# A change to a kernel

A Trainium2 kernel in raw Bass. Each change is traced through the code before it is run; then its result is given, and at the end why.

## The inputs

From the reference program:

~~~python
D_MODEL = 1024
BATCH = 1
SEQ = 512
DEPTH = 2
N_A = DEPTH // 2
N_B = DEPTH - N_A
POOL_WINDOWS = (2, 4, 8, 16)
N_POOL_GROUPS = len(POOL_WINDOWS)
GROUP_CH = D_MODEL // N_POOL_GROUPS
HEAD_DIM = 64
N_Q_HEADS = D_MODEL // HEAD_DIM
N_KV_HEADS = 4
Q_PER_KV = N_Q_HEADS // N_KV_HEADS
WINDOW = 128
BLOCK = 128
ROPE_THETA = 10000.0
ATTN_SCALE = 1.0 / math.sqrt(HEAD_DIM)
NEG_INF = -1e30
D_FF = 2816
CONV_WIDTH = 3
RMS_EPS = 1e-6
DEPTH_2 = 1
PLE_DIM = 256
M_HEADS = 4
M_HEAD_DIM = 128
M_WIDTH = M_HEADS * M_HEAD_DIM
M_CHUNK = 64
A_HEADS = 8
A_KV_GROUPS = 2
A_HEAD_DIM = 64
A_WIDTH = A_HEADS * A_HEAD_DIM
KV_WIDTH = A_KV_GROUPS * A_HEAD_DIM
CMP_BLOCK = 32
CMP_STRIDE = 16
CMP_HIDDEN = 128
SEL_BLOCK = 64
N_SELECT = 16
WINDOW_2 = 512
A_Q_BLOCK = 32
ALIBI_MAX = 8.0
MIX_WIDTH = M_WIDTH + A_WIDTH
IN_WIDTH = 4 * M_WIDTH + 2 * M_HEADS + A_WIDTH + 6 * KV_WIDTH + 3 * A_HEADS
D_FF_2 = 2048
EPS = 1e-6
NEG = -1e30
BIG = 1e30
_drawn_inputs = setup_inputs
def setup_inputs(seed=0):
    out = dict(first_inputs(seed))
    for name, value in second_inputs(seed + 1).items():
        if name != "x":
            out[name + "_2"] = value
    return out
def setup_inputs(seed=0):
    import zlib
    import numpy as np
    out = dict(_drawn_inputs(seed))
    spreads = {}
    factors = {'ffn_conv_b': 3.301,
     'ln1_g_2': 3.012,
     'mlstm_norm_g_2': 6.759,
     'cmp_pos_k_2': 8.0,
     'cmp_pos_v_2': 27.941,
     'cmp_k_w1_2': 3.596,
     'cmp_k_w2_2': 3.654,
     'ln2_g_2': 3.13,
     'conv_b_2': 8.0,
     'ple_norm_g_2': 64.0}
    for name, (base, spread) in spreads.items():
        noise = np.random.default_rng([zlib.crc32(name.encode()), seed]).standard_normal(out[name].shape)
        drawn = base * np.exp(spread * noise) if base else spread * noise
        out[name] = __import__('jax').numpy.asarray(drawn.astype(out[name].dtype))
    for name, factor in factors.items():
        out[name] = (out[name] * factor).astype(out[name].dtype)
    return out
~~~

## The kernel

This version passes the check below. Parts that the changes do not touch are left out, as marked.

~~~python
import math
from contextlib import ExitStack
import numpy as np
import concourse.bass as bass
from concourse import mybir
ALU = mybir.AluOpType
ACT = mybir.ActivationFunctionType
F32 = mybir.dt.float32
F32R = mybir.dt.float32r
I32 = mybir.dt.int32
U32 = mybir.dt.uint32
AX = mybir.AxisListType.X
P = 128
S = 512
D = 1024
KD = 8
# ... lines 17 to 43 left out
def build(nc, A, out):
    with ExitStack() as ctx:
# ... lines 46 to 56 left out
        def sem(name):
            return ctx.enter_context(nc.semaphore(name))
# ... lines 59 to 69 left out
        RB = sb("RB", [P, S])
# ... lines 71 to 75 left out
        psum = ctx.enter_context(nc.psum_tensor("ps", [P, 8, S], F32))
        banks = [psum[:, i, :] for i in range(8)]
        turned = banks[4:] + banks[:4]
# ... lines 79 to 133 left out
        Y = sub("Y", [P, KD, S], 16384)
# ... lines 135 to 175 left out
        s_x = [sem(f"x_in{c}") for c in range(KD)]
        s_cols, s_cols0, s_ident, s_init = sem("cols_in"), sem("first_cols_in"), sem("ident_in"), sem("constants_set")
        s_xt, s_pg = [sem(f"x_tokens_in{n}") for n in range(4)], sem("pool_gain_made")
        s_xq = sem("x_tokens_squared_dve")
        s_raw = [sem(f"piece_in{i}") for i in range(NRAW)]
        s_hi, s_lo = sem("piece_high"), sem("piece_low")
        s_used, s_acc = sem("piece_used"), sem("tile_summed")
        s_hh, s_hl = sem("rhs_high"), sem("rhs_low")
        s_sq, s_sum = sem("x_squared"), sem("squares_added")
        s_bnd = sem("band_summed")
        s_stat, s_var, s_rs = sem("mean_square"), sem("variance"), sem("root")
        s_spread, s_rb, s_gsum = sem("root_spread"), sem("root_kept"), sem("squares_added_gpsimd")
        s_psq, s_pev, s_pea, s_pair, s_merge = (sem(n) for n in ("m_squared", "m_taken", "m_taken_act", "m_paired", "m_merged"))
        s_qsum = sem("closing_squares_added")
        s_psc, s_xd = sem("m_scaled"), sem("x_added")
        s_band, s_z, s_za, s_zd = sem("band_in"), sem("z_summed"), sem("z_taken_act"), sem("z_taken_dve")
        s_u, s_c2, s_c1, s_c0 = sem("u_taken"), sem("conv_two"), sem("conv_one"), sem("conv_zero")
        s_gl, s_pm, s_ah, s_al = sem("gate_made"), sem("gated"), sem("down_high"), sem("down_low")
        s_pos, s_rot, s_sin = sem("positions_in"), sem("angle_steps"), sem("sine_made")
        s_mask, s_tri, s_trig = sem("mask_in"), sem("mask_made"), sem("tables_scaled")
        s_swap = [sem("halves_exchanged0"), sem("halves_exchanged1")]
        s_tq, s_ts, s_tu, s_rd = sem("turn_copied"), sem("turned_sine"), sem("turned_cosine"), sem("turned")
        s_wv, s_wvt_p, s_wvt = sem("v_taken"), sem("v_transposed"), sem("v_tokens")
        s_wqk, s_wpv, s_wsel, s_wsm, s_wex, s_wnm, s_wtr, s_wcp, s_wpa, s_wav, s_wst, s_wsk = (
            sem(n) for n in ("w_scores", "w_before_copied", "w_selected", "w_maxima", "w_exps", "w_scaled",
                             "w_transposed", "w_copied", "w_parted", "w_summed", "w_sums_inverted", "w_sinks_set"))
        s_dist, s_cmp, s_pe2, s_w2, s_w1 = (
            sem(n) for n in ("dist_in", "cmp_in", "pe_in", "w2_in", "w1_in"))
        s_zev, s_blk = sem("z_taken"), sem("blocks_made")
        s_hid, s_gelu, s_cmm, s_kct = sem("hidden"), sem("hidden_gelu"), sem("compressed"), sem("compressed_taken")
        s_vtp, s_vtc = sem("tokens_turned"), sem("tokens_taken")
        s_gtr, s_gsg, s_gst, s_gac = sem("gates_turned"), sem("gates_made"), sem("gate_steps"), sem("gate_steps_act")
        s_gtm, s_gcol, s_gmf = sem("log_gates_turned"), sem("log_gates_taken"), sem("forget_gates_moved")
        s_qk, s_sm, s_ex, s_nm, s_cp0, s_cp1, s_av, s_ob, s_vst = (
            sem(n) for n in ("scores", "maxima", "exps", "scaled", "copied_first", "copied_second",
                             "summed", "out_taken", "vector_steps"))
        s_mo, s_mev, s_mtp, s_mtc = sem("mo_made"), sem("m_taken_z"), sem("values_turned"), sem("values_taken")
        s_mb, s_mnb, s_md, s_me, s_ms, s_mq, s_mm, s_ma = (
            sem(n) for n in ("l_spread", "l_spread_kept", "l_decay", "l_decay_exp", "l_decay_masked", "l_scores",
                             "l_weighted", "l_summed"))
        s_mabs, s_mst, s_mpow, s_mrow, s_mbr, s_mn = (
            sem(n) for n in ("l_den_abs", "l_steps", "l_root", "l_rows_scaled", "l_rows_turned", "l_gated"))
        s_p, s_ph, s_pl = sem("p_in"), sem("p_high"), sem("p_low")
        s_pu, s_psg, s_pgt, s_fsq, s_fsum, s_tail, s_xl, s_y = (
            sem(n) for n in ("gate_taken", "gate_tanh", "gate_times", "final_squared", "final_squares_added",
                             "last_tiles_summed", "x_added_last", "y_made"))
        s_yg, s_out = sem("y_gained"), [sem(f"out{i}") for i in range(2)]
        HELD = 4
        acc_base, used = {}, {}
        n_acc = n_used = 0
        def group(name, g, start, nk, tiles, closing=False):
            nonlocal n_acc, n_used
            acc_base[name, g] = n_acc
            held = HELD if closing else 1
            for n in range(start, start + nk - held):
                n_used += 1
                used[n] = (s_used, n_used)
            n_acc += tiles * (2 if closing else 1)
            for n in range(start + nk - held, start + nk):
                used[n] = (s_acc, n_acc)
        for n in (0, 2):
            used[n] = (s_used, n // 2 + 1)
            used[n + 1] = (s_z, 2 * n + 4)
        n_used = 2
        for l, name in enumerate(("0", "1", "2")):
            for g in range(NG[l]):
                group("in" + name, g, first["in" + name] + 8 * g, 8, 4)
            for g in range(2):
                group("out" + name, g, first["out" + name] + NTILE[l] * g, NTILE[l], 4, l < 2 and g == 1)
            if l == 0:
                group("kv", 0, first["kv"], 8, 4)
                for g in range(2):
                    group("q", g, first["q"] + 8 * g, 8, 4)
# ... lines 249 to 262 left out
        def x_at(v, c, half=1):
# ... lines 264 to 268 left out
        CHAIN_AT = [k + 1 + sum(p <= k for p in (0, 1, 3, 5, 7)) for k in range(12)]
        SPREAD_AT = [n - 2 for n in CHAIN_AT]
        def rhs_at(f, c, half=1):
# ... lines 272 to 277 left out
        def tile_at(q, c, half=1):
# ... lines 279 to 287 left out
        def scaled_at(q, c, half=1):
# ... lines 289 to 346 left out
        def split_high(e, n):
# ... lines 348 to 353 left out
            e.activation(split_in[n][0][:, 0:width], raws[n % NRAW][:, 0:width], ACT.Copy,
# ... lines 355 to 394 left out
        def multiply_late(e, n, outs, j, k):
# ... lines 396 to 406 left out
            if k == LATE - 1:
                e.wait_ge(s_rb, j + 1)
# ... lines 409 to 429 left out
        def spread(e, k, bank):
            e.wait_ge(s_rs, CHAIN_AT[k])
            for b in range(4):
                m = e.matmul(bank[:, b * P:(b + 1) * P], st[:, 4 + b:5 + b].to_broadcast([P, P]), ident[:, :],
                             start=b == 0, stop=True, skip_group_check=True, is_transpose=True)
            m.then_inc(s_spread, 1)
        def keep_root(e, k, bank):
            e.wait_ge(s_spread, SPREAD_AT[k])
            e.activation(RB[:, :], bank[:, :], ACT.Copy).then_inc(s_rb, 1)
# ... lines 439 to 467 left out
        def half_spread(e, q, half):
            e.wait_ge(s_rs, CHAIN_AT[POST_CHAIN[q]] - 1 + half)
            bank, o = half_bank(q, half), 256 - 256 * half
            for b in range(2):
                m = e.matmul(bank[:, o + b * P:o + (b + 1) * P], st[:, 4 + 2 * half + b:5 + 2 * half + b].to_broadcast([P, P]),
                             ident[:, :], start=b == 0, stop=True, skip_group_check=True, is_transpose=True)
            m.then_inc(s_spread, 1)
# ... lines 475 to 483 left out
        L_BANKS = (banks, turned, turned)
        def rhs_high(e, j, c, half=None):
            v, f, gain = RHS[j]
            if f == 4:
                e.wait_ge(*used[first["o"] + 8 + (3 if c < 4 else 7)])
            elif f == 7 and c < EARLY[4]:
                e.wait_ge(*used[first["wo2"] + 8 + c])
            elif c == 0:
                e.wait_ge(*used[BEFORE[f]])
            e.wait_ge(*x_at(v, c, 1 if half is None else half))
            t = slice(0, S) if half is None else slice(256 * half, 256 * half + 256)
            e.activation(Hh[:, c, t], X[:, c, t], ACT.Copy,
                         scale=1.0 if gain is None else col(gain, c)).then_inc(s_hh, 1)
        def rhs_low(e, j, c, half=None):
            v, f, gain = RHS[j]
            e.wait_ge(s_hh, rhs_at(f, c, 1 if half is None else half))
            t = slice(0, S) if half is None else slice(256 * half, 256 * half + 256)
            e.scalar_tensor_tensor(Hl[:, c, t], X[:, c, t], 1.0 if gain is None else col(gain, c),
                                   Hh[:, c, t].bitcast(F32), ALU.mult, ALU.subtract).then_inc(s_hl, 1)
        def rhs_square(e, j, c):
            v, f, gain = RHS[j]
            e.wait_ge(*x_at(v, c))
            e.activation(M[:, c, :], X[:, c, :], ACT.Square, scale=ROOT_D).then_inc(s_sq, 1)
        SUM_BEFORE = {2: (1,), 3: (2, 3), 4: (4,), 5: (5, 6, 7)}
        SUM_BEFORE_LATE = {2: (1, 2), 3: (3,), 4: (4,), 5: (5,), 6: (6, 7)}
        SUM_BEFORE_FIRST = {4: (1,), 5: (5, 3, 6, 7)}
        def sum_at(j, n):
            return 7 * j + n - (2 if j else 0)
        def dve_sums(e, j, k):
            table = SUM_BEFORE_FIRST if j == 0 else SUM_BEFORE if j < 4 else SUM_BEFORE_LATE
            order = [c for i in sorted(table) for c in table[i]]
            for c in table.get(k, ()):
                if j == 0 and c < 5:
                    e.wait_ge(s_gsum, (c + 1) // 2)
                else:
                    e.wait_ge(s_sq, 8 * j + c + 1)
                if c != order[0]:
                    e.wait_ge(s_sum, sum_at(j, order.index(c)))
                if c == order[0]:
                    e.scalar_tensor_tensor(M[:, 0, :], M[:, 0, :], EPS / P, M[:, c, :], ALU.add, ALU.add).then_inc(s_sum, 1)
                else:
                    e.tensor_tensor(M[:, 0, :], M[:, 0, :], M[:, c, :], ALU.add).then_inc(s_sum, 1)
        def gpsimd_sums(e):
            for c in (1, 3):
                e.wait_ge(s_sq, c + 2)
                e.tensor_tensor(M[:, c, :], M[:, c, :], M[:, c + 1, :], ALU.add).then_inc(s_gsum, 1)
        def act_rhs(e, j, k):
            if j < 4:
                if k == 0:
                    for half in range(2):
                        for c in range(3):
                            if half or c > (0 if j == 0 else 1):
                                rhs_high(e, j, c, half)
                            if half == 0 and c == 0:
                                for i in range(1 if j == 0 else 3, 4):
                                    act_take(e, j, i)
                            if j == 0 and 0 < 3 * half + c < 5:
                                split_high(e, 5 + 3 * half + c)
                    rhs_square(e, j, 0)
                elif k < 6:
                    rhs_high(e, j, k + 2)
                    rhs_square(e, j, k)
                    if k == 5:
                        rhs_square(e, j, 6)
                        rhs_square(e, j, 7)
                return
            for c in range(EARLY[j], 4) if k == 0 else range(k + 3, min(k + 4, KD)):
                rhs_high(e, j, c)
            for c in range(2) if k == 0 else range(k + 1, min(k + 2, KD)):
                rhs_square(e, j, c)
        def pe_first_group(e, j, name, nk, outs, free):
            f = RHS[j][1]
            bank = J_BANKS[j][STAT_BANK]
# ... lines 557 to 563 left out
                    wh, wl = split_in[n]
                    o = 0
                    for i, b in enumerate(outs):
                        w = b.shape[0]
                        if k == 0 and half == 0:
                            e.wait_ge(*free[i])
                        if w == GATE_ROWS:
                            c = slice(256 * half, 256 * half + 256)
                            m = multiply_gates(e, b[:, c], n, Hh[:, k, c], Hl[:, k, c], k == 0 and half == 0, False)
                        else:
                            m = multiply_half(e, b, wh[:, o:o + w], wl[:, o:o + w], Hh[:, k, :], Hl[:, k, :], half,
                                              k == 0 and half == 0, False)
                        o += w
                        if half == 0 and (k, i) == ((0, 3) if j == 0 else (1, 2)):
                            half_spread(e, j, 1)
                        if j > 0 and k == 0 and half == 0 and i == 0:
                            e.wait_ge(s_qsum, added_at(j + 1, 0, 0))
                            turn_half(e, j, 1, 0, T[5])
                        if j > 0 and k == 0 and half == 0 and i == 1:
                            e.wait_ge(s_psq, tile_at(j, 7, 1))
                            turn_half(e, j, 1, 1, T[POST_T[j][7]])
                    if half:
                        m.then_inc(s_used, 1)
            for k in range(halved, nk):
                e.wait_ge(s_hl, rhs_at(f, k))
                multiply(e, first[name] + k, outs, Hh[:, k, :], Hl[:, k, :], k, nk, joined=halved > 0,
                         late=free if k == 0 else ())
                if k == (7 if j < 4 else 6):
                    e.wait_ge(s_sum, sum_at(j, 7 if j else 5))
                    turn_squares(e, bank, M[:, 0, :])
                elif k == 7:
                    spread(e, PRE_CHAIN[j], bank)
        POST_GAIN = ("mix_post0", "ffn_post0", "mix_post1", "ffn_post1")
        POST_CHAIN = (1, 3, 5, 7)
        POST_BANK = 4
        POST_T = ((5, 6, 7, 0, 1, 2, 3, 4),) + ((5, 6, 7, 0, 0, 1, 2, 6),) * 3
        def post_gain(q, c):
            return pgain[:, c:c + 1] if q == 0 else col(POST_GAIN[q], c)
        def post_square(e, q, c, bank, done, scale=ROOT_D):
            e.wait_ge(*done)
            if q == 1 and c == 3:
                e.wait_ge(s_sin, 2)
            e.activation(T[POST_T[q][c]], bank[:, :], ACT.Square, scale=scale).then_inc(s_psq, 1)
        def post_take(e, q, c, bank):
            e.wait_ge(s_psq, tile_at(q, c))
            e.tensor_scalar(M[:, c, :], bank[:, :], post_gain(q, c), None, ALU.mult).then_inc(s_pev, 1)
        def post_pair(e, q, c):
            a, b = T[POST_T[q][c]], T[POST_T[q][c + 1]]
            e.tensor_tensor(a, a, b, ALU.add).then_inc(s_pair, 1)
        def post_merge(e, q, c, d, pair, count):
            a, b = T[POST_T[q][c]], T[POST_T[q][d]]
            e.wait_ge(s_pair, pairs_at(q) + pair)
            if count > 1:
                e.wait_ge(s_merge, count - 1)
            e.tensor_tensor(a, a, b, ALU.add).then_inc(s_merge, 1)
        def pe_close(e, q, name, xh, xl, nk):
            n = first[name] + 2 * nk - HELD
# ... lines 621 to 656 left out
        def act_take(e, q, i):
            e.activation(M[:, 4 + i, 256:512], Q_BANKS[q][i][:, 256:512], ACT.Copy,
# ... lines 659 to 684 left out
        def scale_m(e, q, c, half=None):
            if c == 0:
                e.wait_ge(s_spread, SPREAD_AT[POST_CHAIN[q]] - (1 if half == 0 else 0))
# ... lines 688 to 693 left out
        def add_m_dve(e, q, c, half=None):
# ... lines 695 to 770 left out
        def act_pool_mixer(e):
            for c in range(KD):
                e.wait_ge(s_x[c], 16)
                e.activation(Hh[:, c, :], X[:, c, :], ACT.Copy, scale=col("mix_pre0", c)).then_inc(s_hh, 1)
# ... lines 775 to 780 left out
            for n, pair in ((0, 0), (1, 0), (2, 0), (0, 1), (2, 1)):
                e.wait_ge(s_z, 4 * pair + n + 1)
                e.wait_ge(s_rs, 1 if n < 2 else 2)
                e.activation(Z[:, n, pair * 512:pair * 512 + 512], banks[Z_BANK[4 * pair + n]][:, :], ACT.Copy,
# ... lines 785 to 788 left out
            for half in range(2):
# ... lines 790 to 796 left out
                if half == 0:
                    for n in (2, 3):
                        e.activation(M[:, n, :], banks[4 + n][:, :], ACT.Copy, scale=pgain[:, n:n + 1]).then_inc(s_pea, 1)
# ... lines 800 to 803 left out
        def dve_pool_mixer(e):
# ... lines 805 to 818 left out
            for n, pair in ((3, 0), (1, 1), (3, 1)):
                e.wait_ge(s_z, 4 * pair + n + 1)
                e.wait_ge(s_rs, 1 if n < 2 else 2)
                e.tensor_scalar(Z[:, n, pair * 512:pair * 512 + 512], banks[Z_BANK[4 * pair + n]][:, :],
# ... lines 823 to 928 left out
        def act_after(e, l, g, k):
# ... lines 930 to 940 left out
            elif k == 5:
                for i in range(2):
                    e.wait_ge(s_pm, A0[l] + 2 * g + i + 1)
                    e.activation(AH[l][:, 2 * g + i, :], T[4 + i], ACT.Copy).then_inc(s_ah, 1)
        def dve_take(e, l, g):
            for i in range(4):
                e.wait_ge(*summed(f"in{l}", g, i))
                if g == 0 and i == 0:
                    e.wait_ge(s_rb, FFN_J[l] + 1)
                if l == 2 and g > 0 and i > 1:
                    e.wait_ge(s_pm, A0[l] + 2 * g - 2 + i - 1)
                e.tensor_tensor(T[i], L_BANKS[l][4 * (g % 2) + i][:, :], RB[:, :], ALU.mult).then_inc(s_u, 1)
# ... lines 953 to 976 left out
        def pe_ffn(e, l):
            j, q, G, nt = FFN_J[l], FFN_Q[l], NG[l], NTILE[l]
            name, out = f"in{l}", f"out{l}"
            for g in range(G):
# ... lines 981 to 984 left out
                for k in range(8):
# ... lines 986 to 989 left out
                    else:
                        multiply(e, first[name] + 8 * g + k, outs, Hh[:, k, :], Hl[:, k, :], k, 8,
                                 late=[(s_rb, j + 1)] if k == 0 and g == 1 else ())
# ... lines 993 to 1063 left out
                    if l == 0 and h == 0:
                        dve_rotation(e, k)
                if l < 2 and h == 1:
                    dve_close(e, q + 1)
                    continue
                for i in range(4):
                    b = L_BANKS[l][4 * ((G + h) % 2) + i]
                    if l < 2:
                        post_take(e, q + 1, i, b)
                        if i % 2:
                            post_pair(e, q + 1, i - 1)
                    else:
                        add_tile(e, 6, 4 * h + i, b, summed("out2", h, i))
        def add_tile(e, v, c, bank, done):
            e.wait_ge(*done)
            e.tensor_tensor(X[:, c, :], bank[:, :], X[:, c, :], ALU.add).then_inc(s_xd, 1)
        def dve_summed_rhs(e, j, k):
            for c in range(EARLY[j], 4) if k == 0 else range(k + 3, min(k + 4, KD)):
                rhs_low(e, j, c)
            dve_sums(e, j, k)
            if k == 7:
                variance(e, PRE_CHAIN[j], J_BANKS[j][STAT_BANK])
        def gpsimd_ffn(e, l):
            j, q, G = FFN_J[l], FFN_Q[l], NG[l]
            if l < 2:
                for half in range(2):
                    half_root(e, q, half)
            if l == 0:
                gpsimd_sums(e)
            root(e, PRE_CHAIN[j])
            for g in range(G):
                gpsimd_after(e, l, g)
            if l < 2:
                post_merge(e, q + 1, 0, 2, 2, MERGES[q + 1])
        def act_rotation(e, k):
            if k == 7:
                e.wait_ge(s_al, FT)
                e.dma_start(T[0].bitcast(I32), A["pos"]).then_inc(s_pos, 16)
            elif k in (13, 18):
                n = (13, 18).index(k)
                e.wait_ge(s_rot, 10 + 8 * n)
                e.activation(T[4 - n], T[0], ACT.Sin).then_inc(s_sin, 1)
        def dve_rotation(e, k):
            pos, ang, turns = T[0], T[1], T[2]
            if k == 9:
                e.wait_ge(s_pos, 16)
                e.tensor_copy(turns, pos.bitcast(I32)).then_inc(s_rot, 1)
                e.wait_ge(s_rot, 1)
                e.tensor_scalar(ang, turns, col("invf", 0), None, ALU.mult).then_inc(s_rot, 1)
            elif k in (10, 15):
                n = (10, 15).index(k)
                turn, done = 0.25 * n, 2 + 8 * n
                e.wait_ge(s_rot, done)
                e.tensor_scalar(turns, ang, 1.0 / (2 * math.pi), turn, ALU.mult, ALU.add).then_inc(s_rot, 1)
                e.wait_ge(s_rot, done + 1)
                e.tensor_scalar(turns, turns, MAGIC, None, ALU.add).then_inc(s_rot, 1)
                e.wait_ge(s_rot, done + 2)
# ... lines 1121 to 1163 left out
        def act_turn_copy(e, t):
            name, g, tile, b0, m0 = TURN[t]
            for i in range(2):
# ... lines 1167 to 1171 left out
                e.activation(M[:, m0 + i, :], banks[b0 + i][:, :], ACT.Copy).then_inc(s_tq, 1)
        def dve_cosine(e, t):
            m0 = TURN[t][4]
            if t == 0:
                e.wait_ge(s_sin, 2)
                e.tensor_tensor(T[3], T[3], RB[:, :], ALU.mult).then_inc(s_trig, 1)
                e.scalar_tensor_tensor(T[4], T[4], col("side", 0), RB[:, :], ALU.mult, ALU.mult).then_inc(s_trig, 1)
# ... lines 1179 to 1252 left out
        def act_beat(e, b):
            u = b
            if u < 16 and u % 4:
# ... lines 1256 to 1258 left out
                e.activation(wSb[u % NW][:, :, 0:P],
                             psum[:, 4:6, :].rearrange("p b (j c) -> p (b j) c", j=2)[:, :, 0:P],
                             ACT.Copy).then_inc(s_wpv, 1)
            act_exps(e, b - 1)
            u = b - 2
            if 0 <= u < 16:
# ... lines 1265 to 1267 left out
                e.activation(wPT[u % NW][:, :, :], banks[6][:, :].rearrange("p (j c) -> p j c", j=4),
                             ACT.Copy).then_inc(s_wcp, 1)
            u = b - 3
            if 0 <= u < 16:
# ... lines 1272 to 1275 left out
                e.activation(Hh[:, 2 * p:2 * p + 2, n * P:(n + 1) * P],
                             banks[7][:, 0:256].rearrange("p (c t) -> p c t", c=2), ACT.Copy).then_inc(s_hh, 1)
        def dve_beat(e, b):
            u = b
            if u < 16:
# ... lines 1281 to 1287 left out
                if n == 0:
                    if u >= NW:
                        e.wait_ge(s_wtr, u - NW + 1)
                    e.tensor_tensor(sx[:, :, 0:P], own, wneg[:, :].unsqueeze(1).to_broadcast([P, 4, P]),
                                    ALU.add).then_inc(s_wsel, 1)
                else:
                    e.wait_ge(s_tri, 1)
                    e.wait_ge(s_wpv, parted(u))
                    e.copy_predicated(sx[:, :, 0:P], wtri[:, :].unsqueeze(1).to_broadcast([P, 4, P]),
# ... lines 1297 to 1301 left out
            if 0 <= u < 16:
# ... lines 1303 to 1306 left out
                e.tensor_tensor(sx[:, :, 0:P], sx[:, :, 0:P], sc[:, 8:12].unsqueeze(2).to_broadcast([P, 4, P]),
# ... lines 1308 to 1348 left out
        def act_window(e):
            for what, *i in WIN:
# ... lines 1351 to 1369 left out
                elif what == "vt":
                    for n in range(2):
                        e.wait_ge(s_wvt_p, n + 1)
                        e.activation(wvt[:, :, n * P:(n + 1) * P],
                                     banks[2 + n][:, :].rearrange("p (n c) -> p n c", n=4),
                                     ACT.Copy).then_inc(s_wvt, 1)
                elif what == "beat":
                    act_beat(e, i[0])
        def dve_window(e):
            for what, *i in WIN:
# ... lines 1380 to 1400 left out
                elif what == "v":
                    e.wait_ge(s_rb, 2)
                    for n in range(2):
                        e.wait_ge(*summed("kv", 0, 2 + n))
                        e.tensor_tensor(wv[:, n, :], banks[2 + n][:, :], RB[:, :], ALU.mult).then_inc(s_wv, 1)
# ... lines 1406 to 1613 left out
        def act_copies(e, b):
            u = b - 2
            if 0 <= u < NU:
                tb = UNITS[u][1]
                e.wait_ge(s_tr0, u + 1)
                if UNITS[u][0] == "c":
                    r0 = 64 * (tb % 2)
                    e.activation(big[r0:r0 + 64, cmp_plane(tb), :], turned[6][0:64, :], ACT.Copy).then_inc(s_cp0, 1)
                else:
                    if LAST_USE[u] > 0:
                        e.wait_ge(s_av, LAST_USE[u])
                    e.activation(unit_t(u, 0), turned[6][:, 0:blocks_of(u) * P], ACT.Copy).then_inc(s_cp0, 1)
            n = EVENT_OF.get(b - 3, -1)
            if n >= 0 and EVENTS[n][0][-1] == b - 3 and EVENTS[n][3][-1] == 1:
                _, tb, r, ws = EVENTS[n]
                e.wait_ge(s_av, n + 1)
                e.activation(big[:, Q2 + r:Q2 + r + 2, tb * P:(tb + 1) * P],
                             turned[7][:, 0:2 * P].rearrange("p (r q) -> p r q", r=2), ACT.Copy).then_inc(s_ob, 1)
        def dve_unit(e, b, step):
            u = b
            if 0 <= u < NU:
# ... lines 1635 to 1646 left out
                if UNITS[u][0] == "c":
# ... lines 1648 to 1654 left out
                    e.tensor_tensor(pv, pv, cmp_sc(0).unsqueeze(2).to_broadcast([P, 8, 32]), ALU.subtract).then_inc(s_sm, 1)
# ... lines 1656 to 1668 left out
            if 0 <= u < NU:
                e.wait_ge(s_ex, u + 1)
                tb = UNITS[u][1]
                if UNITS[u][0] == "c":
# ... lines 1673 to 1681 left out
                    e.tensor_tensor(pv, pv, cmp_sc(2).unsqueeze(2).to_broadcast([P, 8, 32]), ALU.mult).then_inc(s_nm, 1)
                    step += 3
                else:
# ... lines 1685 to 1700 left out
                    if n > 1:
                        pv = Sb[u % 4].rearrange("p g (x q) -> p (g x) q", q=L)
                        m = e.tensor_tensor(pv, pv, inv.unsqueeze(2).to_broadcast([P, 2 * n, L]), ALU.mult)
# ... lines 1704 to 1723 left out
        def pe_lane_spread(e, h):
            if h > 0:
                e.wait_ge(s_mn, h)
            for n in range(4):
                m = e.matmul(LB[:, n * P:(n + 1) * P], lcol[:, 4 * n + h:4 * n + h + 1].to_broadcast([P, P]), ident[:, :],
# ... lines 1729 to 1770 left out
        def act_lane_spread(e, h):
            e.wait_ge(s_mb, h + 1)
            e.activation(LT[0], LB[:, :], ACT.Copy).then_inc(s_mnb, 1)
        def act_lane(e, h, s):
            if s == 0:
                e.wait_ge(s_mtp, h + 1)
                e.activation(mvt[:, h % 2, :, 0:P], LN[:, :].rearrange("p (n c) -> p n c", n=4), ACT.Copy).then_inc(s_mtc, 1)
# ... lines 1778 to 1833 left out
        def dve_lane_rows(e, h):
# ... lines 1835 to 1838 left out
            e.tensor_tensor(LT[1][:, 0:3 * P].rearrange("p (b c) -> p b c", b=3),
                            LN[:, 0:3 * LD].rearrange("p (b c) -> p b c", b=3)[:, :, 0:P],
                            c1[:, 0:3].unsqueeze(2).to_broadcast([P, 3, P]), ALU.mult)
            e.tensor_scalar(LT[1][:, 3 * P:S], l_rows(3), c1[:, 3:4], None, ALU.mult).then_inc(s_mrow, 1)
        s_mdx, s_mg = sem("l_divisor"), sem("l_gate")
        s_tr0, s_tr1 = sem("transposed_first"), sem("transposed_second")
# ... lines 1845 to 1967 left out
        def act_gates(e, k):
# ... lines 1969 to 1974 left out
            elif k == 4:
                e.wait_ge(s_gtm, 1)
                e.activation(gcol, turned[GATE_BANK][:, 128:144], ACT.Copy).then_inc(s_gcol, 1)
                turned_logs = turned[GATE_BANK][:, 144:288].rearrange("p (n c) -> p n c", n=4)
                e.activation(emc.rearrange("p (n c) -> p n c", n=4), turned_logs[:, :, 0:4], ACT.Exp).then_inc(s_gcol, 1)
                e.activation(lcol.rearrange("p (n c) -> p n c", n=4), turned_logs[:, :, 32:36],
                             ACT.Copy).then_inc(s_gcol, 1)
# ... lines 1982 to 2006 left out
                e.tensor_tensor(zi, zi, zf, ALU.subtract).then_inc(s_gst, 1)
                e.wait_ge(s_gst, 6)
                e.tensor_tensor_scan(lf, zi, zi, 0.0, ALU.max, ALU.max).then_inc(s_gst, 1)
            elif k == 3:
                e.wait_ge(s_gst, 7)
                e.scalar_tensor_tensor(l1, zf, -1.0, lf, ALU.mult, ALU.subtract).then_inc(s_gst, 1)
                e.tensor_scalar(T[7][32:36, :], lf, -1.0, None, ALU.mult).then_inc(s_gst, 1)
                e.wait_ge(s_gsg, 1)
                e.tensor_scalar(gsig[:, 0, 0:24:3], gsig[:, 0, 0:24:3], col("rv", 0), None, ALU.mult).then_inc(s_gst, 1)
        def load_w1(e, n, s_in):
            e.dma_start(w1[n][:, :, :], A["cmp_w1"][n].rearrange("(c p) m -> p c m", p=P)).then_inc(s_in, 16)
        def act_second(e):
            for what, *i in MIX:
                if what in MIX_PIECE and i[1:] != [0]:
                    k = i[0]
                    if what == "z0":
                        act_rhs(e, 3, k)
                    high_ahead(e, MIX_PIECE[what] + k)
                    if what == "w1" and 4 <= k < 4 + EARLY[4]:
                        rhs_high(e, 4, k - 4)
                    if what == "z0" and k == 4:
                        e.wait_ge(*used[first["z"] - 1])
                        e.dma_start(bias[:, :, :].rearrange("p h t -> p (h t)"), const("dist")).then_inc(s_dist, 16)
                        e.dma_start(cb[:, :, :].rearrange("p b c -> p (b c)"), const("cmp")).then_inc(s_cmp, 16)
                        e.dma_start(pe2[:, :, :, :], A["cmp_pe"]).then_inc(s_pe2, 16)
                        e.dma_start(w2[:, :, :], A["cmp_w2"]).then_inc(s_w2, 16)
                    if what == "z0" and k == 7:
                        e.wait_ge(s_sum, sum_at(3, 7))
                        load_w1(e, 0, s_w1)
                    if what == "z1" and k == 0:
                        keep_root(e, PRE_CHAIN[3], J_BANKS[3][STAT_BANK])
                        load_w1(e, 1, s_w2)
                elif what == "cmp" and i[0] == 5:
                    e.wait_ge(s_hid, 1)
                    e.activation(hid[:, :, 0:62],
                                 turned[CMP_BANK][:, 128:256].rearrange("p (i n) -> p i n", i=2)[:, :, 0:62],
                                 ACT.Gelu_apprx_tanh).then_inc(s_gelu, 1)
                elif what == "cmp" and i[0] == 6:
                    for n in range(2):
                        e.wait_ge(s_vtp, n + 1)
                        e.activation(vtok[:, n, :, :], turned[5 + n][:, :].rearrange("p (n c) -> p n c", n=4),
                                     ACT.Copy).then_inc(s_vtc, 1)
                elif what == "gates":
                    act_gates(e, i[0])
                elif what == "logs":
                    act_logs(e)
                elif what == "unit":
                    act_exps_of(e, i[0] - 1)
                elif what == "copy":
                    act_copies(e, i[0])
                elif what == "mo" and i[1] == 0:
                    h = i[0]
                    e.wait_ge(*taken(MO + h))
                    e.activation(big[:, MO + h, :], big[:, MO + h, :], ACT.Tanh, scale=0.5).then_inc(s_mo, 1)
                elif what == "lane_spread":
# ... lines 2062 to 2066 left out
                elif what == "fill":
# ... lines 2068 to 2075 left out
                    e.activation(Hh[:, k, :], big[:, Q2 + k if k < 4 else MQ + k - 4, :], ACT.Copy).then_inc(s_hh, 1)
        def dve_second(e):
            step = 0
            for what, *i in MIX:
# ... lines 2080 to 2094 left out
                elif what == "blocks":
# ... lines 2096 to 2103 left out
                    for hf in range(2):
                        e.tensor_tensor(
                            blk[n][64 * par:64 * par + 64, 8 * hf:8 * hf + 8, 31 * g:31 * g + 31],
                            a0[:, hf:hf + 31, :].rearrange("p n c -> p c n"),
                            pe2[64 * g:64 * g + 64, n, par, 8 * hf:8 * hf + 8].unsqueeze(2).to_broadcast([64, 8, 31]),
# ... lines 2109 to 2122 left out
                elif what == "mtake":
# ... lines 2124 to 2127 left out
                    if at_ < MK:
                        e.scalar_tensor_tensor(big[:, at_, :], b[:, :], 128 ** -0.5, RB[:, :], ALU.mult,
                                               ALU.mult).then_inc(s_mev, 1)
                    else:
                        e.tensor_tensor(big[:, at_, :], b[:, :], RB[:, :], ALU.mult).then_inc(s_mev, 1)
# ... lines 2133 to 2148 left out
                    e.wait_ge(s_mo, h + 1)
                    e.tensor_scalar(big[:, MO + h, :], big[:, MO + h, :], 1.0, col("m_g", h), ALU.add,
                                    ALU.mult).then_inc(s_mg, 1)
                elif what == "fill":
                    c = i[0]
                    k = W_ORDERS[0][c]
                    e.wait_ge(s_hh, rhs_at(6, c))
                    e.tensor_tensor(Hl[:, k, :], big[:, Q2 + k if k < 4 else MQ + k - 4, :], Hh[:, k, :].bitcast(F32),
                                    ALU.subtract).then_inc(s_hl, 1)
        def dve_take_z(e, g):
            for n, at_ in enumerate(Z_TILES[g]):
                b = z_banks(g)[n]
                e.wait_ge(*summed("z", g, n))
                if g == 0 and n == 0:
                    e.wait_ge(s_rb, 4)
                if at_ is None:
                    for t, r0 in ((2, 32), (5, 64)):
                        e.tensor_tensor(T[t][0:32, :], b[r0:r0 + 32, :], RB[r0:r0 + 32, :], ALU.mult).then_inc(s_zev, 1)
                    e.wait_ge(s_zev, 5)
                    e.tensor_tensor(T[2][0:32, :], T[2][0:32, :], T[5][0:32, :], ALU.add).then_inc(s_zev, 1)
                elif at_ < Q2:
                    e.tensor_tensor(big[:, at_, :], b, RB[:, :], ALU.mult).then_inc(s_zev, 1)
                else:
                    e.scalar_tensor_tensor(big[:, at_, :], b, -0.125, RB[:, :], ALU.mult, ALU.mult).then_inc(s_zev, 1)
        def gpsimd_second(e):
            half_root(e, 3, 0)
            half_root(e, 3, 1)
            root(e, PRE_CHAIN[3])
            for what, *i in MIX:
                if what == "lane_exp":
                    gpsimd_lane_exp(e, *i)
                elif what == "lane_root":
                    gpsimd_lane_root(e, *i)
        STAT_F, SPREAD_F = (2, 6), (3, 7)
        LAST_ORDER = [(what, i) for i in range(2) for what in ("pg", "pp")] + [(what, i) for what in ("pg", "pp") for i in (2, 3)]
        def last_tile(e, half, i, what, k, n):
            b = turned[(4 if what == "pp" else 0) + (i % 2 if half else i)]
            xh, xl = (Hh, Hl) if what == "pg" else (p_hi, p_lo)
            h, l = (x[:, i * P:(i + 1) * P] for x in split_in[n])
            return multiply_half(e, b, h, l, xh[:, k, :], xl[:, k, :], half, k == 0,
                                 k == (7 if what == "pg" else 1))
        def mean_of_last(e, half):
            c = slice(256 * half, 256 * half + 256)
            bank = turned[STAT_F[half]]
            e.wait_ge(s_fsum, 7 if half == 0 else 9)
            for part in (FT_SQ[0], FT_SQ[6], FT_SQ[7])[:1 + 2 * half]:
                if part is not FT_SQ[0]:
                    e.wait_ge(s_fsq, 11 if part is FT_SQ[6] else 12)
                for b in range(2):
                    m = e.matmul(bank[:, b:b + 1], part[:, 256 * half + b * P:256 * half + (b + 1) * P], mean[:, 0:1],
                                 start=part is FT_SQ[0] and b == 0, stop=True, skip_group_check=True)
            m.then_inc(s_stat, 1)
        def spread_of_last(e, half):
            e.wait_ge(s_rs, CHAIN_AT[11] + half)
            o = 256 * half
            for b in range(2):
                m = e.matmul(turned[SPREAD_F[half]][:, o + b * P:o + (b + 1) * P],
                             st[:, 4 + 2 * half + b:5 + 2 * half + b].to_broadcast([P, P]), ident[:, :], start=b == 0,
                             stop=True, skip_group_check=True, is_transpose=True)
            m.then_inc(s_spread, 1)
        def pe_ple(e):
            pe_first_group(e, 5, ("pg", 0), 8, [turned[n][:, :] for n in range(4)], [x_at(6, c) for c in range(4)])
            e.wait_ge(s_pl, 1)
            for k in range(2):
                multiply(e, first["pp", 0] + k, [turned[4 + n][:, :] for n in range(4)], p_hi[:, k, :],
                         p_lo[:, k, :], k, 2, late=[(s_rb, 6)] if k == 0 else ())
            for what, nk, took in (("pg", 8, s_pu), ("pp", 2, s_pgt)):
# ... lines 2216 to 2224 left out
            for what, i in LAST_ORDER:
                nk, took = (8, s_pu) if what == "pg" else (2, s_pgt)
# ... lines 2227 to 2237 left out
        def act_ple(e):
            e.wait_ge(*used[first["pg", 0] - 1])
            e.dma_start(p_raw[:, :, :], A["pT"].rearrange("(c p) t -> p c t", p=P)).then_inc(s_p, 16)
            for k in range(8):
                act_rhs(e, 5, k)
                high_ahead(e, first["pg", 0] + k)
                if k == 3:
                    e.wait_ge(s_p, 16)
                    e.activation(p_hi[:, :, :], p_raw[:, :, :], ACT.Copy, scale=0.5).then_inc(s_ph, 1)
            keep_root(e, PRE_CHAIN[5], turned[STAT_BANK])
            for i in range(4):
                e.wait_ge(s_pu, i + 1)
                e.activation(T[i], T[i], ACT.Tanh, scale=0.5).then_inc(s_psg, 1)
            for k in range(2):
                high_ahead(e, first["pp", 0] + k)
            for k in range(8):
                high_ahead(e, first["pg", 1] + k)
            for c in range(4):
                e.wait_ge(*x_at(7, c))
                e.activation(FT_SQ[c], X[:, c, :], ACT.Square).then_inc(s_fsq, 1)
            for half in range(2):
                c = slice(256 * half, 256 * half + 256)
                for i in range(4):
                    e.wait_ge(s_pu, 4 + 4 * half + i + 1)
                    e.activation(T[i][:, c], T[i][:, c], ACT.Tanh, scale=0.5).then_inc(s_psg, 1)
                    if half:
                        for n in ((4, 5), (6, 7), (), ())[i]:
                            gain_y(e, n, 0)
                    if half and i < 2:
                        last_square(e, i, 1)
                for n in ((4, 5) if half else (0, 1)):
                    gain_y(e, n, half)
                for i in range(2 * half, 4):
                    last_square(e, i, half)
                for n in ((6, 7) if half else (2, 3)):
                    gain_y(e, n, half)
            e.wait_ge(s_y, 8)
            e.dma_start(out.rearrange("(c p) t -> p c t", p=P)[:, 6, 256:512], Y[:, 6, 256:512]).then_inc(s_out[1], 16)
        def gain_y(e, n, half):
            c = slice(256 * half, 256 * half + 256) if n > 3 else slice(0, S)
            e.activation(Y[:, n, c], X[:, n, c], ACT.Copy, scale=col("final_g", n)).then_inc(s_yg, 1)
        def last_square(e, i, half):
            c = slice(256 * half, 256 * half + 256)
            e.wait_ge(s_xl, 4 * half + i + 1)
            e.activation(FT_SQ[4 + i][:, c], X[:, 4 + i, c], ACT.Square).then_inc(s_fsq, 1)
        def last_gate(e, i, half):
            c = slice(256 * half, 256 * half + 256)
            e.wait_ge(s_tail, 8 + LAST_ORDER.index(("pg", i)) + 1 if half else i + 1)
            b = turned[i % 2 if half else i]
            e.tensor_tensor(T[i][:, c], b[:, c], RB[:, c], ALU.mult).then_inc(s_pu, 1)
        def last_product(e, i, half):
            c = slice(256 * half, 256 * half + 256)
            n = 4 + 4 * half + i
            e.wait_ge(s_tail, 8 + LAST_ORDER.index(("pp", i)) + 1 if half else 4 + i + 1)
            e.wait_ge(s_psg, n + 1)
            b = turned[4 + (i % 2 if half else i)]
            e.scalar_tensor_tensor(T[i][:, c], T[i][:, c], 1.0, b[:, c], ALU.add, ALU.mult).then_inc(s_pgt, 1)
            e.wait_ge(s_pgt, n + 1)
            e.tensor_tensor(X[:, 4 + i, c], X[:, 4 + i, c], T[i][:, c], ALU.add).then_inc(s_xl, 1)
        def last_sum(e, i, half):
            c = slice(256 * half, 256 * half + 256)
            e.wait_ge(s_fsq, 4 + 4 * half + i + 1)
            e.wait_ge(s_fsum, 3 + 4 * half + i)
            e.tensor_tensor(FT_SQ[0][:, c], FT_SQ[0][:, c], FT_SQ[4 + i][:, c], ALU.add).then_inc(s_fsum, 1)
# ... lines 2302 to 2305 left out
        def make_y(e, pair, half):
            t = slice(256 * half, 256 * half + 256)
            if pair == 0:
                e.wait_ge(s_spread, SPREAD_AT[11] + half)
            e.wait_ge(s_yg, 2 * pair + 2 + (4 if half and pair > 1 else 0))
            y = Y[:, 2 * pair:2 * pair + 2, t]
            e.tensor_tensor(y, y, turned[SPREAD_F[half]][:, t].unsqueeze(1).to_broadcast([P, 2, 256]),
                            ALU.mult).then_inc(s_y, 1)
        def dve_ple(e):
# ... lines 2315 to 2321 left out
            for i in range(4):
                e.wait_ge(*summed(("pg"), 0, i))
                if i == 0:
                    e.wait_ge(s_rb, 6)
                e.tensor_tensor(T[i], turned[i][:, :], RB[:, :], ALU.mult).then_inc(s_pu, 1)
# ... lines 2327 to 2335 left out
                e.wait_ge(s_pgt, i + 1)
                e.tensor_tensor(X[:, i, :], X[:, i, :], T[i], ALU.add).then_inc(s_xd, 1)
            for i in range(1, 4):
                e.wait_ge(s_fsq, i + 1)
                if i > 1:
                    e.wait_ge(s_fsum, i - 1)
                e.tensor_tensor(FT_SQ[0], FT_SQ[0], FT_SQ[i], ALU.add).then_inc(s_fsum, 1)
            for i in range(4):
                last_gate(e, i, 0)
            for i in range(4):
                last_product(e, i, 0)
            for i in range(4):
                last_sum(e, i, 0)
            last_gate(e, 0, 1)
            last_product(e, 0, 1)
            last_sum(e, 0, 1)
            last_gate(e, 1, 1)
            last_variance(e, 0)
            last_product(e, 1, 1)
            last_sum(e, 1, 1)
            last_gate(e, 2, 1)
            for pair in range(3):
                make_y(e, pair, 0)
            last_gate(e, 3, 1)
            last_product(e, 2, 1)
            last_product(e, 3, 1)
            make_y(e, 3, 0)
            last_variance(e, 1)
            for pair in range(4):
                make_y(e, pair, 1)
        def gpsimd_ple(e):
            root(e, PRE_CHAIN[5])
            for half in range(2):
                o = 2 * half
                e.wait_ge(s_var, CHAIN_AT[11] + half)
                e.tensor_tensor(st[:, 4 + o:6 + o], st[:, o:o + 2], st[:, 128:130], ALU.pow).then_inc(s_rs, 1)
        def sp_store(e):
            o3 = out.rearrange("(c p) t -> p c t", p=P)
            for half in range(2):
                t = slice(256 * half, 256 * half + 256)
                for i in range(4 - half):
                    e.wait_ge(s_y, 4 * half + i + 1)
                    e.dma_start(o3[:, 2 * i:2 * i + 2, t], Y[:, 2 * i:2 * i + 2, t]).then_inc(s_out[half], 16)
            e.wait_ge(s_y, 8)
            e.dma_start(o3[:, 7, 256:512], Y[:, 7, 256:512]).then_inc(s_out[1], 16)
            e.wait_ge(s_out[0], 64)
            e.wait_ge(s_out[1], 80)
        with nc.Block() as block:
            @block.sync
            def _(e):
                sp_load(e)
                sp_store(e)
            @block.tensor
            def _(e):
                pe_pool_mixer(e)
                pe_ffn(e, 0)
                pe_window(e)
                pe_ffn(e, 1)
                pe_second(e)
                pe_ffn(e, 2)
                pe_ple(e)
            @block.vector
            def _(e):
                dve_pool_mixer(e)
                dve_ffn(e, 0)
                dve_window(e)
                dve_ffn(e, 1)
                dve_second(e)
                dve_ffn(e, 2)
                dve_ple(e)
            @block.scalar
            def _(e):
# ... lines 2408 to 2547 left out
~~~

## The check

Each version is built for the chip and then run in the instruction-level simulator with its race detector on. The run must end, and the outputs must be finite and agree with the reference within bounds. A version can fail by a data race, a semaphore race, a deadlock, NaN or inf, wrong values, a read of memory that it has not written, or a refusal by the build. The simulator fills memory that was never written with NaN and refuses most reads of bytes that still belong to an earlier tile.

## Change 1, to the kernel above

~~~diff
--- before.py
+++ after.py
@@ -219,6 +219,7 @@
         s_pu, s_psg, s_pgt, s_fsq, s_fsum, s_tail, s_xl, s_y = (
             sem(n) for n in ("gate_taken", "gate_tanh", "gate_times", "final_squared", "final_squares_added",
                              "last_tiles_summed", "x_added_last", "y_made"))
+        s_yp = sem("y_made_gpsimd")
         s_yg, s_out = sem("y_gained"), [sem(f"out{i}") for i in range(2)]
         HELD = 4
         acc_base, used = {}, {}
@@ -2271,7 +2272,10 @@
                     last_square(e, i, half)
                 for n in ((6, 7) if half else (2, 3)):
                     gain_y(e, n, half)
-            e.wait_ge(s_y, 8)
+            e.wait_ge(s_spread, SPREAD_AT[11] + 1)
+            e.wait_ge(s_pu, 12)
+            e.activation(RB[:, 256:512], turned[SPREAD_F[1]][:, 256:512], ACT.Copy).then_inc(s_rb, 1)
+            e.wait_ge(s_y, 7)
             e.dma_start(out.rearrange("(c p) t -> p c t", p=P)[:, 6, 256:512], Y[:, 6, 256:512]).then_inc(s_out[1], 16)
         def gain_y(e, n, half):
             c = slice(256 * half, 256 * half + 256) if n > 3 else slice(0, S)
@@ -2361,7 +2365,7 @@
             last_product(e, 3, 1)
             make_y(e, 3, 0)
             last_variance(e, 1)
-            for pair in range(4):
+            for pair in (0, 2, 3):
                 make_y(e, pair, 1)
         def gpsimd_ple(e):
             root(e, PRE_CHAIN[5])
@@ -2369,14 +2373,21 @@
                 o = 2 * half
                 e.wait_ge(s_var, CHAIN_AT[11] + half)
                 e.tensor_tensor(st[:, 4 + o:6 + o], st[:, o:o + 2], st[:, 128:130], ALU.pow).then_inc(s_rs, 1)
+            e.wait_ge(s_rb, 7)
+            e.wait_ge(s_yg, 4)
+            y = Y[:, 2:4, 256:512]
+            e.tensor_tensor(y, y, RB[:, 256:512].unsqueeze(1).to_broadcast([P, 2, 256]), ALU.mult).then_inc(s_yp, 1)
         def sp_store(e):
             o3 = out.rearrange("(c p) t -> p c t", p=P)
             for half in range(2):
                 t = slice(256 * half, 256 * half + 256)
-                for i in range(4 - half):
-                    e.wait_ge(s_y, 4 * half + i + 1)
+                for i in (0, 2, 1) if half else range(4):
+                    if half and i == 1:
+                        e.wait_ge(s_yp, 1)
+                    else:
+                        e.wait_ge(s_y, 4 * half + i + (0 if half and i else 1))
                     e.dma_start(o3[:, 2 * i:2 * i + 2, t], Y[:, 2 * i:2 * i + 2, t]).then_inc(s_out[half], 16)
-            e.wait_ge(s_y, 8)
+            e.wait_ge(s_y, 7)
             e.dma_start(o3[:, 7, 256:512], Y[:, 7, 256:512]).then_inc(s_out[1], 16)
             e.wait_ge(s_out[0], 64)
             e.wait_ge(s_out[1], 80)
~~~

### Trace

1. The diff, hunk by hunk.
   - A new semaphore `s_yp` ("y_made_gpsimd").
   - `act_ple`: the closing `wait_ge(s_y, 8)` becomes waits on `s_spread` and `s_pu`, an ACT copy of `turned[SPREAD_F[1]][:, 256:512]` into `RB[:, 256:512]` incrementing `s_rb`, then `wait_ge(s_y, 7)` before the row 6 store.
   - `dve_ple`: the second half runs `make_y` for pairs 0, 2, 3 only.
   - `gpsimd_ple`: waits on `s_rb` 7 and `s_yg` 4, then multiplies `Y[:, 2:4, 256:512]` by `RB`, incrementing `s_yp`.
   - `sp_store`: second-half order 0, 2, 1, with changed thresholds; the last wait falls from 8 to 7.

2. `s_yp` has one increment, on GpSimd, and one wait, `e.wait_ge(s_yp, 1)` on SP. No other engine raises it, so that wait has one meaning.

3. Counts on `s_y`. First half: pairs 0, 1, 2, then 3, giving 1 to 4. Second half: pair 0 gives 5, pair 2 gives 6, pair 3 gives 7. In `sp_store` with half 1, i=0 waits 4+0+1 = 5; i=2 waits 4+2+0 = 6; i=1 waits on `s_yp`. Rows 6 and 7 wait for 7, which is pair 3. Each store names the increment that made its rows. No wait for 8 remains in the printed lines, so this count cannot hang.

4. Counts on `s_out[1]`. SP stores pairs 0, 2, 1 and row 7, and ACT stores row 6: five DMAs of 16 make 80, as `e.wait_ge(s_out[1], 80)` asks. `s_out[0]` keeps four, or 64.

5. Counts on `s_yg`. ACT in its first half raises 1 and 2 for n=0, 1 and 3 and 4 for n=2, 3, each over all 512 columns, because `gain_y` slices by half only for n > 3. The GpSimd wait at 4 therefore covers `Y[:, 2:4, 256:512]`. The DVE write of pair 1 in half 0 touches columns 0 to 255 only. The writers of Y are disjoint or ordered here.

6. Counts on `s_spread`. `CHAIN_AT[11]` is 12 + 5 = 17 and `SPREAD_AT[11]` is 15. `spread_of_last` raises 15 for half 0 and 16 for half 1. The ACT wait at `SPREAD_AT[11] + 1` is 16, so the two PE transposes into columns 256 to 511 have been completed before ACT reads. The bank is `turned[7]`, that is `banks[3]`.

7. Is `RB[:, 256:512]` still wanted when ACT overwrites it? Printed final-phase readers are the four `T[i]` takes (`s_pu` 1 to 4), `last_gate` half 0 (5 to 8) and half 1 (9 to 12). `last_gate(e, 3, 1)` is the twelfth, and the ACT wait is `s_pu` 12. `last_product` and `make_y` do not read RB. The overwrite is ordered.

8. Does `s_rb` 7 mean the new copy? `keep_root` raises it once for each of the six roots, and `dve_ple` waits for 6 as the last. The new ACT copy makes 7, from the same engine. Any other increment would be in left-out lines; the printed ones agree on six.

9. Legality of the GpSimd operation: both inputs and the output are F32 in SBUF, with RB broadcast over the pair dimension. The Trainium skill's PSUM page says GpSimd cannot touch PSUM, and this instruction does not; the route through RB serves that rule. The pipeline of ACT copy, `s_rb`, GpSimd, `s_yp`, SP store has a completion wait at each link.

10. Could a cycle form? ACT needs `s_spread` 16, which needs PE, which needs `s_rs` 18 from GpSimd; GpSimd makes that increment before its new `s_rb` wait. DVE's remaining steps do not wait on `s_yp` or `s_rb` 7. No cycle appears.

11. Who else reads `banks[3]` around the copy? `make_y` on DVE takes `turned[SPREAD_F[half]][:, t].unsqueeze(1)`. For half 1 that is `turned[7][:, 256:512]`, exactly the operand of the new ACT copy, on all 128 partitions. Is anything ordering ACT's read against DVE's? DVE's pair 0 waits for `s_spread` 16 and `s_yg` 4; pair 2 waits for `s_yg` 10; pair 3 for `s_yg` 12. All twelve `s_yg` increments precede the new copy on ACT, so none of them tells of its end. ACT in turn waits for `s_spread` 16 and `s_pu` 12, both before DVE's second-half `make_y`; its `s_y` 7 wait comes after the copy.

12. Do the two overlap in time? `s_pu` 12 comes from `last_gate(e, 3, 1)`, ahead of `last_product(e, 2, 1)`, `last_product(e, 3, 1)` and `last_variance(e, 1)` on DVE. The half 1 mean itself waits for `s_fsq` 12, so ACT's last square is finished, and only short `gain_y` copies remain on ACT while the statistics go through PE, DVE, GpSimd and PE again. Both engines then most likely stand at the same `s_spread` 16 and start together: ACT streams 256 columns while DVE streams pair 0, then pairs 2 and 3, from the same bank.

13. Is read against read harmless? The Trainium skill's PSUM page says no: any two different engines on one bank and quadrant at once raise `PSUM_COLLISION`, ScalarE read with VectorE read included, and the colliding readers mostly get wrong data. Before the change, DVE alone read this spread bank in the second half. `post_take` waiting on ACT's `s_psq` before reading the same bank fits that discipline.

14. Forecast weighed: counts, RB reuse, Y ownership and stores all close. What stays open is the pair of unordered reads of `banks[3]` by ACT's new copy and DVE's `make_y`, released by one semaphore value. The expected first failure is a PSUM bank conflict in the race detector; the residual doubt is whether two reads are counted as a conflict there.

Verdict before the run: it fails with a data race (chance of passing: 30 in 100).

### Result

The version failed with a data race.

~~~text
PsumBankConflict: PSUM bank conflict (core 0): DVE READ(ps) and the earlier Activation READ(ps) both use PSUM bank 3, partitions 0-31, and nothing orders them: the earlier instruction is Activation instruction #1260 and engine DVE is only synchronized with Activation instructions through #1257.
Prior Instruction I-16236 : ACT Activation wait:S[gate_taken]>=12 out=[dt.float32@RB_67_set+256:[[512, 128], [1, 256]]] in=[dt.float32@ps_set+1792:[[4096, 128], [1, 256]], 0, 1, 0] func=ActivationFunctionType.Copy  update:S[root_kept]++1
Current Instruction I-13252 : DVE TensorTensor wait:S[y_gained]>=2 out=[dt.float32@Y_219_set+256:[[4096, 128], [512, 2], [1, 256]]] in=[dt.float32@Y_219_set+256:[[4096, 128], [512, 2], [1, 256]], dt.float32@ps_set+1792:[[4096, 128], [0, 2], [1, 256]]] op=AluOpType.mult  update:S[y_made]++1
~~~

## Trying a fix

Step 11 found it: Activation #1260 copies `ps` bank 3, while DVE, ordered only through #1257, reads it for pair 0. That instruction waits `y_gained` 2, not step 11's 4. DVE needs the copy's `root_kept` increment; pair 0's wait also covers pairs 2 and 3.

~~~diff
--- before.py
+++ after.py
@@ -2312,4 +2312,6 @@
             if pair == 0:
                 e.wait_ge(s_spread, SPREAD_AT[11] + half)
+                if half:
+                    e.wait_ge(s_rb, 7)
             e.wait_ge(s_yg, 2 * pair + 2 + (4 if half and pair > 1 else 0))
             y = Y[:, 2 * pair:2 * pair + 2, t]
~~~

The seventh `s_rb` increment is the copy's own completion, so all second-half DVE reads of bank 3 follow it. The copy needs `s_spread` 16 and `s_pu` 12, both reached without a second-half `make_y`, and ACT waits for `s_y` 7 only afterwards, so no cycle forms. GpSimd still makes pair 1. A left-out user of `s_rb`, `RB` or Y's bytes could still expose a second fault, but the printed lines show none. Chance of passing: 92 in 100.

The patched version passed the check.

The run confirms that one `s_rb` wait in `make_y` cures the fault in the simulator; the patched version was not run on a chip. GpSimd keeps pair 1. What is given up is DVE's start on pair 0 at `s_spread` 16: it now waits for ACT's copy as well. Raising ACT's `e.wait_ge(s_y, 7)` above the copy, in place of the patch's wait, would order the reads the other way, with GpSimd then held until pair 3; it was not tried. Both waits together would deadlock.

## Why change 1 failed

The rule is in the Trainium skill's PSUM page: two engines on one bank and quadrant at once collide, ScalarE read with VectorE read included, and colliding readers mostly get wrong data. Before the change DVE alone read that spread bank in the second half, so its wait on PE's transposes was enough. The values could come out wrong on a chip whenever the two reads overlap; this was not run there.

The trace in hindsight. Steps 11 to 13 decided it. Step 11 has one false number: "pair 0 waits for `s_spread` 16 and `s_yg` 4". `make_y` gives 2 * 0 + 2 = 2; 4 is pair 1's value. Its 10 and 12 for pairs 2 and 3 recount correctly, and the conclusion stands. The doubt in step 14, whether two reads count as a conflict, is settled by the message. Step 8's count of `s_rb` and step 7's list of `RB` readers rested partly on left-out lines; the patched version relies on both and passed. The overlap in time in step 12 stays likely on a chip, not run.

To carry over. When a change gives a PSUM bank a user on a further engine, as a copy into SBUF for GpSimd does here, check that its access is ordered against every other engine's access to the same bank and quadrant, even where both only read; a shared wait on the producing matmul's semaphore orders neither reader against the other.
